# Sparse-attention block: softmax sign convention, deferred normalisation, fp32 probability-value products, and pooled storage for the split activations

A Trainium2 kernel in Tile, reviewed for correctness before it was run.

## The reference

~~~python
import math
import jax, jax.numpy as jnp
from jax import lax
import numpy as np
D_MODEL = 1024
BATCH = 1
SEQ = 512
DEPTH = 2
N_MIXERS = 2
N_HGRN_LAYERS = (DEPTH + 1) // 2
N_DSA_LAYERS = DEPTH // 2
HGRN_EXPAND = 128
HGRN_HEADS = D_MODEL // HGRN_EXPAND
HGRN_DK = HGRN_EXPAND
HGRN_DV = D_MODEL // HGRN_HEADS
HGRN_CHUNK = 32
ATT_HEADS = 16
ATT_HEAD_DIM = D_MODEL // ATT_HEADS
ATT_KV_HEADS = 2
ATT_GROUP = ATT_HEADS // ATT_KV_HEADS
IDX_HEADS = 8
IDX_HEAD_DIM = 64
TOPK_MAX = 256
Q_BLOCK = 128
DSA_SPLITS = (ATT_HEADS * ATT_HEAD_DIM, ATT_KV_HEADS * ATT_HEAD_DIM, ATT_KV_HEADS * ATT_HEAD_DIM,
              IDX_HEADS * IDX_HEAD_DIM, IDX_HEAD_DIM, IDX_HEADS)
DSA_IN_WIDTH = sum(DSA_SPLITS)
REL_BUCKETS = 32
REL_MAX_DIST = 128
D_FF = 2816
CONV_WIDTH = 3
EPS = 1e-6
NEG_BIG = -1e30
TINY = 1e-30
kernel_name = "hybrid_hgrn2_dsa_convffn_trunk"
def rms_norm(x, gain):
    xf = x.astype(jnp.float32)
    y = xf * lax.rsqrt(jnp.mean(xf * xf, axis=-1, keepdims=True) + EPS)
    return (y * gain.astype(jnp.float32)).astype(x.dtype)
def hgrn2_mixer(x, w_in, w_out, gate_norm, lower_bound):
    B, L, _ = x.shape
    n_chunks = L // HGRN_CHUNK
    proj = x @ w_in
    q, f, i, g = jnp.split(proj, 4, axis=-1)
    f32 = f.astype(jnp.float32)
    lb = lower_bound.astype(jnp.float32)
    forget = lb + (1.0 - lb) * jax.nn.sigmoid(f32)
    log_f = jnp.log(jnp.maximum(forget, TINY))
    k = (1.0 - lb) * jax.nn.sigmoid(-f32)
    def to_chunks(t, d):
        t = t.astype(jnp.float32).reshape(B, n_chunks, HGRN_CHUNK, HGRN_HEADS, d)
        return t.transpose(1, 0, 3, 2, 4)
    qc, kc, ic, gc = to_chunks(q, HGRN_DK), to_chunks(k, HGRN_DK), to_chunks(i, HGRN_DV), to_chunks(log_f, HGRN_DK)
    causal = jnp.tril(jnp.ones((HGRN_CHUNK, HGRN_CHUNK), dtype=bool))[None, None, :, :, None]
    def step(S, inp):
        qb, kb, ib, gb = inp
        b = jnp.cumsum(gb, axis=2)
        diff = b[:, :, :, None, :] - b[:, :, None, :, :]
        decay = jnp.where(causal, jnp.exp(jnp.where(causal, diff, 0.0)), 0.0)
        scores = jnp.einsum('bhtd,bhsd,bhtsd->bhts', qb, kb, decay)
        o = jnp.einsum('bhts,bhsv->bhtv', scores, ib) + jnp.einsum('bhtd,bhdv->bhtv', qb * jnp.exp(b), S)
        b_last = b[:, :, -1:, :]
        S_new = jnp.exp(b_last[:, :, 0, :])[..., None] * S + jnp.einsum('bhsd,bhsv->bhdv', kb * jnp.exp(b_last - b), ib)
        return S_new, o
    S0 = jnp.zeros((B, HGRN_HEADS, HGRN_DK, HGRN_DV), jnp.float32)
    _, o = lax.scan(step, S0, (qc, kc, ic, gc))
    o = o.transpose(1, 0, 3, 2, 4).reshape(B, L, HGRN_HEADS, HGRN_DV)
    o = o * lax.rsqrt(jnp.mean(o * o, axis=-1, keepdims=True) + EPS) * gate_norm.astype(jnp.float32)
    o = o * jax.nn.silu(g.astype(jnp.float32)).reshape(B, L, HGRN_HEADS, HGRN_DV)
    return o.reshape(B, L, D_MODEL).astype(x.dtype) @ w_out
def t5_causal_bucket(rel):
    n = jnp.maximum(rel, 0)
    max_exact = REL_BUCKETS // 2
    nf = jnp.maximum(n, max_exact).astype(jnp.float32)
    large = max_exact + (jnp.log(nf / max_exact) / math.log(REL_MAX_DIST / max_exact)
                         * (REL_BUCKETS - max_exact)).astype(jnp.int32)
    large = jnp.minimum(large, REL_BUCKETS - 1)
    return jnp.where(n < max_exact, n, large)
def dsa_mixer(x, w_in, w_out, rel_bias):
    B, L, _ = x.shape
    top_k = min(TOPK_MAX, L // 4)
    n_blocks = L // Q_BLOCK
    proj = x @ w_in
    cuts = np.cumsum(DSA_SPLITS)[:-1].tolist()
    q, k, v, q_idx, k_idx, w_idx = jnp.split(proj, cuts, axis=-1)
    q = q.reshape(B, L, ATT_KV_HEADS, ATT_GROUP, ATT_HEAD_DIM)
    q_idx = q_idx.reshape(B, L, IDX_HEADS, IDX_HEAD_DIM)
    w_idx = w_idx * (IDX_HEADS ** -0.5 * IDX_HEAD_DIM ** -0.5)
    def blockify(t):
        return jnp.moveaxis(t.reshape(B, n_blocks, Q_BLOCK, *t.shape[2:]), 1, 0)
    key_pos = jnp.arange(L, dtype=jnp.int32)
    starts = jnp.arange(n_blocks, dtype=jnp.int32) * Q_BLOCK
    def one_block(args):
        qb, qib, wb, start = args
        q_pos = start + jnp.arange(Q_BLOCK, dtype=jnp.int32)
        dots = jnp.einsum('bthd,bsd->bths', qib, k_idx).astype(jnp.float32)
        scores = jnp.einsum('bths,bth->bts', jax.nn.relu(dots), wb.astype(jnp.float32))
        admissible = key_pos[None, :] <= q_pos[:, None]
        scores = jnp.where(admissible[None], scores, NEG_BIG)
        _, sel = lax.top_k(scores, top_k)
        k_sel = jax.vmap(lambda kk, ii: kk[ii])(k, sel).reshape(B, Q_BLOCK, top_k, ATT_KV_HEADS, ATT_HEAD_DIM)
        v_sel = jax.vmap(lambda vv, ii: vv[ii])(v, sel).reshape(B, Q_BLOCK, top_k, ATT_KV_HEADS, ATT_HEAD_DIM)
        logits = jnp.einsum('btkgd,btskd->btkgs', qb, k_sel).astype(jnp.float32) * (ATT_HEAD_DIM ** -0.5)
        rel = q_pos[None, :, None] - sel
        bias = rel_bias.astype(jnp.float32)[t5_causal_bucket(rel)]
        bias = bias.reshape(B, Q_BLOCK, top_k, ATT_KV_HEADS, ATT_GROUP).transpose(0, 1, 3, 4, 2)
        valid = (rel >= 0)[:, :, None, None, :]
        logits = jnp.where(valid, logits + bias, NEG_BIG)
        probs = jax.nn.softmax(logits, axis=-1)
        out = jnp.einsum('btkgs,btskd->btkgd', probs, v_sel.astype(jnp.float32))
        return out.reshape(B, Q_BLOCK, D_MODEL).astype(x.dtype)
    out = lax.map(one_block, (blockify(q), blockify(q_idx), blockify(w_idx), starts))
    out = jnp.moveaxis(out, 0, 1).reshape(B, L, D_MODEL)
    return out @ w_out
def conv_ffn(x, w_up, conv_w, conv_b, w_down):
    h = x @ w_up
    C = h.shape[-1]
    h = lax.conv_general_dilated(h, conv_w[:, None, :].astype(h.dtype), window_strides=(1,),
                                 padding=[(CONV_WIDTH - 1, 0)],
                                 dimension_numbers=('NWC', 'WIO', 'NWC'),
                                 feature_group_count=C) + conv_b
    gate, up = jnp.split(h, 2, axis=-1)
    return (jax.nn.silu(gate) * up) @ w_down
def setup_inputs(seed: int = 0) -> dict:
    key = jax.random.key(seed)
    ks = jax.random.split(key, 16)
    D = D_MODEL
    def dense(k, shape, fan_in):
        return jax.random.normal(k, shape, jnp.float32) * fan_in ** -0.5
    return {
        "x": jax.random.normal(ks[0], (BATCH, SEQ, D), jnp.float32),
        "attn_norm": 1.0 + 0.05 * jax.random.normal(ks[1], (DEPTH, D), jnp.float32),
        "ffn_norm": 1.0 + 0.05 * jax.random.normal(ks[2], (DEPTH, D), jnp.float32),
        "hgrn_w_in": dense(ks[3], (N_HGRN_LAYERS, D, 4 * D), D),
        "hgrn_w_out": dense(ks[4], (N_HGRN_LAYERS, D, D), D),
        "hgrn_gate_norm": 1.0 + 0.05 * jax.random.normal(ks[5], (N_HGRN_LAYERS, HGRN_DV), jnp.float32),
        "hgrn_lower_bounds": 0.1 * jax.random.normal(ks[6], (N_HGRN_LAYERS, D), jnp.float32),
        "dsa_w_in": dense(ks[7], (N_DSA_LAYERS, D, DSA_IN_WIDTH), D),
        "dsa_w_out": dense(ks[8], (N_DSA_LAYERS, D, D), D),
        "rel_bias": 0.1 * jax.random.normal(ks[9], (REL_BUCKETS, ATT_HEADS), jnp.float32),
        "ffn_w_up": dense(ks[10], (DEPTH, D, 2 * D_FF), D),
        "ffn_conv_w": dense(ks[11], (DEPTH, CONV_WIDTH, 2 * D_FF), CONV_WIDTH),
        "ffn_conv_b": 0.01 * jax.random.normal(ks[12], (DEPTH, 2 * D_FF), jnp.float32),
        "ffn_w_down": dense(ks[13], (DEPTH, D_FF, D), D_FF),
        "final_norm": 1.0 + 0.05 * jax.random.normal(ks[14], (D,), jnp.float32),
    }
def reference(x, attn_norm, ffn_norm, hgrn_w_in, hgrn_w_out, hgrn_gate_norm, hgrn_lower_bounds,
              dsa_w_in, dsa_w_out, rel_bias, ffn_w_up, ffn_conv_w, ffn_conv_b, ffn_w_down, final_norm):
    lb_soft = jax.nn.softmax(hgrn_lower_bounds.astype(jnp.float32), axis=0)
    lower_bounds = jnp.cumsum(lb_soft, axis=0) - lb_soft[0]
    h = x
    for layer in range(DEPTH):
        j = layer // N_MIXERS
        hn = rms_norm(h, attn_norm[layer])
        if layer % N_MIXERS == 0:
            mix = hgrn2_mixer(hn, hgrn_w_in[j], hgrn_w_out[j], hgrn_gate_norm[j], lower_bounds[j])
        else:
            mix = dsa_mixer(hn, dsa_w_in[j], dsa_w_out[j], rel_bias)
        h = h + mix
        h = h + conv_ffn(rms_norm(h, ffn_norm[layer]), ffn_w_up[layer], ffn_conv_w[layer],
                         ffn_conv_b[layer], ffn_w_down[layer])
    return rms_norm(h, final_norm)
_drawn_inputs = setup_inputs
def setup_inputs(seed=0):
    import zlib
    import numpy as np
    out = dict(_drawn_inputs(seed))
    spreads = {}
    factors = {'rel_bias': 5.201, 'ffn_conv_b': 4.448}
    for name, (base, spread) in spreads.items():
        noise = np.random.default_rng([zlib.crc32(name.encode()), seed]).standard_normal(out[name].shape)
        drawn = base * np.exp(spread * noise) if base else spread * noise
        out[name] = __import__('jax').numpy.asarray(drawn.astype(out[name].dtype))
    for name, factor in factors.items():
        out[name] = (out[name] * factor).astype(out[name].dtype)
    return out
~~~

## The kernel before

This version passed the check below.

Parts that the change does not touch are left out, as marked.

~~~python
from contextlib import ExitStack
import concourse.bass as bass
import concourse.tile as tile
from concourse import mybir
from concourse._compat import with_exitstack
from concourse.masks import make_identity
F32 = mybir.dt.float32
F32R = mybir.dt.float32r
BF16 = mybir.dt.bfloat16
U8 = mybir.dt.uint8
AF = mybir.ActivationFunctionType
ALU = mybir.AluOpType
PSUM = bass.MemoryType.PSUM
DRAM = bass.MemoryType.DRAM
P = 128
D = 1024
T = 512
KB = D // P
TT = T // P
EPS = 1e-6
NEG = -1e30
TINY = 1e-30
DFF = 2816
FB = DFF // P
NH = 8
AH = 16
BAND = 384
LEVELS = (4, 8, 16)
REL_BUCKETS = 32
REL_MAX = 128
START, RATE, LEV = 3.8, 0.55, 1.25
@with_exitstack
def trunk(ctx: ExitStack, tc: tile.TileContext, xT, vecs, convs, hgrn_w_in, hgrn_w_out, dsa_w_in, dsa_w_out,
          rel_bias, ffn_w_up, ffn_w_down, c_masks, c_onehot, out, dbg=None, stop=99):
    nc = tc.nc
    dbg = dbg or {}
    ctx.enter_context(tc.manual_schedule(engines={mybir.EngineType.PE}))
    const = ctx.enter_context(tc.tile_pool(name="const", bufs=1))
    wraw = ctx.enter_context(tc.tile_pool(name="wraw", bufs=3))
    wsp = ctx.enter_context(tc.tile_pool(name="wsp", bufs=3))
    ps = ctx.enter_context(tc.tile_pool(name="ps", bufs=8, space=PSUM))
    dram = ctx.enter_context(tc.tile_pool(name="dram", bufs=1, space=DRAM))
    def bank(name):
        return ps.tile([P, 512], F32, name=name, tag="bank")
    def show(key, ap):
        if key in dbg:
            nc.sync.dma_start(dbg[key], ap)
    xp = ctx.enter_context(tc.tile_pool(name="xp", bufs=1))
    hT = xp.tile([P, KB, T], F32, name="hT")
    xh = xp.tile([P, KB, T], F32R, name="xh")
    xl = xp.tile([P, KB, T], F32R, name="xl")
    nrm = ctx.enter_context(tc.tile_pool(name="nrm", bufs=2))
    cols = const.tile([P, 49], F32, name="cols")
    nc.scalar.dma_start(cols, vecs)
    gn_col = cols[:, 48:49]
    ident = const.tile([P, P], F32, name="ident")
    make_identity(nc, ident)
    convc = const.tile([P, 2, 4, 2 * FB], F32, name="convc")
    ones = const.tile([P, 2], F32, name="ones")
    nc.vector.memset(ones, 1.0)
    warm = const.tile([P, 2], F32, name="warm")
    nc.scalar.activation(warm, ones, AF.Exp)
    half = const.tile([P, 4], F32, name="half")
    nc.gpsimd.memset(half, -0.5)
    ones_r = const.tile([P, P], F32R, name="ones_r")
    nc.vector.memset(ones_r.bitcast(F32), 1.0)
    wb = bank("wb")
    for _ in range(8):
        nc.tensor.matmul(wb, ones_r, ones_r[:, None, :].to_broadcast([P, 4, P]), start=True, stop=True)
    rstd_c = const.tile([P, TT], F32, name="rstd_c")
    rstd_r = const.tile([P, T], F32, name="rstd_r")
    far = const.tile([P, AH], F32, name="far")
    sqa = const.tile([P, T], F32, name="sqa")
    Z = dram.tile([AH, BAND], F32, name="Z")
    def gain(base, k):
        return cols[:, base + k:base + k + 1]
    def late_constants():
        yield 6.0
        raw = wraw.tile([P, 1024], F32, name="wr", tag="wr")
# ... lines 80 to 82 left out
        for i in range(3):
            nc.vector.tensor_copy(pairs[:, i], mk[:, None, i * 64:i * 64 + 64].to_broadcast([P, TT, 64]))
        nc.scalar.dma_start(convc.rearrange("p l w b -> p (l w b)"), convs)
        nc.scalar.dma_start(far, bass.AP(tensor=rel_bias.tensor, offset=rel_bias.offset + (REL_BUCKETS - 1) * AH,
                                         ap=[[0, P], [1, AH]]))
        rb, oneh = raw[:REL_BUCKETS, 1000:1000 + AH], raw[:REL_BUCKETS, 576:576 + BAND]
        nc.scalar.dma_start(rb, rel_bias)
        nc.scalar.dma_start(oneh, c_onehot)
        yield 6.0
        pz = bank("pz")
        nc.tensor.matmul(pz[:AH, :BAND], rb, oneh, start=True, stop=True)
        bz = mk[:AH, :BAND]
        nc.vector.memset(bz, NEG)
        nc.scalar.activation(bz[:, 127:383], pz[:AH, :256][:, ::-1], AF.Copy)
        nc.scalar.dma_start(Z, bz)
    def split_gain(base, k):
        nc.scalar.activation(xh[:, k, :], hT[:, k, :], AF.Copy, scale=gain(base, k))
        nc.vector.scalar_tensor_tensor(xl[:, k, :], hT[:, k, :], gain(base, k), xh[:, k, :].bitcast(F32),
                                       op0=ALU.mult, op1=ALU.subtract)
    lo_engine = [nc.vector]
    def split(dst_h, dst_l, src, lo=nc.vector, hi=None):
        if hi:
            hi.tensor_copy(dst_h, src)
        else:
            nc.scalar.activation(dst_h, src, AF.Copy)
        lo.tensor_tensor(dst_l, src, dst_h.bitcast(F32), op=ALU.subtract)
    def wunit(src, nk, n, first=False, dst=None):
        raw = wraw.tile([P, 1024], F32, name="wr", tag="wr")
# ... lines 111 to 114 left out
        else:
            hi = wsp.tile([P, 1024], F32R, name="whi", tag="whi")
            lo = wsp.tile([P, 1024], F32R, name="wlo", tag="wlo")
        split(hi[:, :nk * n], lo[:, :nk * n], raw[:, :nk * n], lo_engine[0], nc.vector if first else None)
        return (hi[:, :nk * n].rearrange("p (k n) -> p k n", k=nk),
                lo[:, :nk * n].rearrange("p (k n) -> p k n", k=nk))
    def mm3(o, ah, al, bh, bl, start, stop):
        nc.tensor.matmul(o, ah, bh, start=start, stop=False)
        nc.tensor.matmul(o, ah, bl, start=False, stop=False)
        nc.tensor.matmul(o, al, bh, start=False, stop=stop)
    def proj_T(w, c0, n=P, hook=None):
        wh, wl = wunit(w[:, c0:c0 + n], KB, n)
        o = bank("pj")
        for k in range(KB):
            mm3(o[:n], wh[:, k, :], wl[:, k, :], xh[:, k, :], xl[:, k, :], k == 0, k == KB - 1)
            yield 0.65
            if hook and k in hook:
                hook[k]()
        return o
    side, done = [], set()
    def add_side(gen, rate=1.0):
        side.append([gen, rate, 0.0])
    def step(e):
        c = next(e[0], None)
        if c is None:
            side.remove(e)
        else:
            e[2] -= c
    def weave(gen):
        for c in gen:
            for e in list(side):
                e[2] += c * e[1]
                while e in side and e[2] > 0:
                    step(e)
    def drain(until=lambda: False):
        while side and not until():
            step(side[0])
            side.append(side.pop(0)) if side else None
    def square(n, pool=None):
        if n == 0:
            nc.scalar.activation(sqa, hT[:, n, :], AF.Square)
        else:
            sq = pool.tile([P, T], F32, name="sq", tag="tmp", bufs=3) if pool else nrm.tile([P, T], F32, name="sq", bufs=1)
            nc.scalar.activation(sq, hT[:, n, :], AF.Square)
            (nc.gpsimd if pool else nc.vector).tensor_tensor(sqa, sqa, sq, op=ALU.add)
    def after_block(base, n):
        if base is not None:
            split_gain(base, n)
        square(n)
        if base is None:
            add_side(turn_out(n))
    def turn_out(n):
        nc.scalar.activation(hT[:, n, :], hT[:, n, :], AF.Copy, scale=gain(40, n))
        yield 4.0 + 1.2 * (n % 4)
        pt = bank("pt")
        for t in range(TT):
            nc.tensor.transpose(pt[:, t * P:(t + 1) * P], hT[:, n, t * P:(t + 1) * P], ident)
        nc.scalar.activation(hT[:, n, :], pt, AF.Copy)
        yield 0.5
    def norm_chain(wait=3.6):
        norms.append(0)
        yield wait
        pq = bank("pq")
        nc.tensor.matmul(pq, ones_r.bitcast(F32), sqa, start=True, stop=True)
        dg = nrm.tile([P, T], F32, name="sq", bufs=1).rearrange("p (a b) -> p a b", b=P)
        ms = nrm.tile([P, TT], F32, name="ms")
        nc.vector.tensor_tensor(dg, pq.rearrange("p (a b) -> p a b", b=P),
                                ident[:, None, :].to_broadcast([P, TT, P]), op=ALU.mult)
        nc.vector.reduce_sum(ms, dg, axis=mybir.AxisListType.X)
        nc.vector.tensor_scalar(ms, ms, 1.0 / D, EPS, op0=ALU.mult, op1=ALU.add)
        nc.gpsimd.tensor_tensor(rstd_c, ms, half, op=ALU.pow)
        yield 4.2
        pr = bank("pr")
        for t in range(TT):
            nc.tensor.transpose(pr[:, t * P:(t + 1) * P], rstd_c[:, t:t + 1].to_broadcast([P, P]), ident)
        nc.scalar.activation(rstd_r, pr, AF.Copy)
        done.add(f"rows{len(norms)}")
# ... lines 192 to 234 left out
    def leave(hf, n, acc, cs):
        h, s2 = hT[:, 6 + n, cs], nrm.tile([P, T], F32, name="sq", bufs=1)[:, :256]
# ... lines 237 to 254 left out
        ms = nrm.tile([P, TT], F32, name="ms")
# ... lines 256 to 265 left out
    def ffn(l, next_base):
        with tc.tile_pool(name=f"ff{l}", bufs=1) as fp, tc.tile_pool(name=f"fw{l}", bufs=2) as fw:
            ah = fp.tile([P, FB, T], F32R, name="ah")
            al = fp.tile([P, FB, T], F32R, name="al")
            ub = [fp.tile([P, T + 2], F32, name=f"ub{i}") for i in range(4)]
            for u in ub:
                nc.gpsimd.memset(u[:, 0:2], 0.0)
            def conv(o, b, i):
                u = ub[i]
                nc.vector.tensor_tensor(u[:, 2:], o, rows(), op=ALU.mult)
                c = fw.tile([P, T], F32, name="c", bufs=4)
# ... lines 277 to 307 left out
    hg = sh.enter_context(tc.tile_pool(name="hg", bufs=1))
    hw = sh.enter_context(tc.tile_pool(name="hw", bufs=2))
    masks = hg.tile([P, len(LEVELS), P], U8, name="masks")
    pairs = hg.tile([P, 3, TT, 64], U8, name="pairs")
    vN = hg.tile([P, TT, D], F32, name="vN")
    oh = hg.tile([P, NH, T], F32R, name="oh")
    ol = hg.tile([P, NH, T], F32R, name="ol")
    lb_e = hg.tile([P, NH], F32, name="lb_e")
    lb = hg.tile([P, NH], F32, name="lb")
    omlb = hg.tile([P, NH], F32, name="omlb")
    lbr = hg.tile([P, NH], F32, name="lbr")
# ... lines 319 to 366 left out
    def fq(h):
        hs = slice(h, h + 1)
        pf = yield from proj_T(w_in, D + h * P)
        f = hw.tile([P, T], F32, name="f", bufs=3)
        k = hw.tile([P, T], F32, name="k", bufs=3)
        def forget():
            fr = hw.tile([P, T], F32, name="fr", tag="tmp", bufs=3)
# ... lines 374 to 382 left out
        q = hw.tile([P, T], F32, name="q", bufs=3)
        nc.vector.tensor_tensor(q, pq, rows(), op=ALU.mult)
        heads[h] = [q, f, k]
    def gate(h):
        pg = yield from proj_T(w_in, 3 * D + h * P)
        g = hw.tile([P, T], F32, name="g")
        nc.vector.tensor_tensor(g, pg, rows(), op=ALU.mult)
        gs = hw.tile([P, T], F32, name="gs", tag="tmp", bufs=3)
# ... lines 391 to 393 left out
    def recur(h):
        q, f, k = heads[h]
        Sd = hw.tile([P, TT, P], F32, name="Sd")
        S1 = hw.tile([P, 2, P], F32, name="S1")
        S2 = hw.tile([P, 2, 256], F32, name="S2")
        qf = hw.tile([P, T], F32, name="qf")
        nc.vector.tensor_tensor(qf, q, f, op=ALU.mult)
        w = [hw.tile([P, T], F32, name=f"w{i}", tag="tmp", bufs=3) for i in range(3)]
        q2, k2, f2 = (a.rearrange("p (n two) -> p n two", two=2) for a in (qf, k, f))
        q4, k4 = (a.rearrange("p (n four) -> p n four", four=4) for a in (qf, k))
        ftree = hw.tile([P, T], F32, name="ftree")
# ... lines 405 to 430 left out
        for i, n in enumerate((512, 512, 256)):
            wh = hw.tile([P, n], F32R, name=f"wh{i}", bufs=1)
            wl = hw.tile([P, n], F32R, name=f"wl{i}", bufs=1)
# ... lines 434 to 452 left out
        while m < T:
# ... lines 454 to 474 left out
            if m in (16, 32):
                kc = hw.tile([P, 256], F32, name="kc")
                nc.scalar.activation(kc.rearrange("p (n m) -> p n m", m=2 * m),
                                     k.rearrange("p (n two m) -> p n two m", two=2, m=2 * m)[:, :, 0, :], AF.Copy)
            if m in LEVELS:
                nc.vector.copy_predicated(
                    Sd, masks[:, LEVELS.index(m), None, :].to_broadcast([P, TT, P]), plv)
            elif m < 128:
                n = P // (2 * m)
                for r in range(P // m):
                    tl, s0 = r // n, r % n * 2 * m
                    nc.scalar.activation(Sd[s0:s0 + m, tl::2, s0 + m:s0 + 2 * m],
                                         plv[r * m:(r + 1) * m, :2, r * m:(r + 1) * m], AF.Copy)
            elif m == 128:
                nc.scalar.activation(S1, plv[:, :2], AF.Copy)
            else:
                nc.scalar.activation(S2, pl.rearrange("p (a b) -> p a b", b=256), AF.Copy)
            m *= 2
        yield 0
        po = bank("po")
        hs = slice(h * P, (h + 1) * P)
        for t in range(TT):
            for s in range(t + 1):
# ... lines 498 to 501 left out
                else:
                    st = S2[:, s, (t - 2) * P:(t - 1) * P]
                nc.tensor.matmul(po[:, t * P:(t + 1) * P], st, vN[:, s, hs], start=s == 0, stop=s == t)
            yield 0.22 * (t + 1)
        sq = hw.tile([P, P], F32, name="sqo")
        so = hw.tile([P, TT], F32, name="so")
        for t in range(TT):
            nc.scalar.activation(sq, po[:, t * P:(t + 1) * P], AF.Square, accum_out=so[:, t:t + 1])
        nc.gpsimd.tensor_scalar(so, so, 1.0 / P, EPS, op0=ALU.mult, op1=ALU.add)
        ro = hw.tile([P, TT], F32, name="ro")
        nc.gpsimd.tensor_tensor(ro, so, half, op=ALU.pow)
        y = hw.tile([P, TT, P], F32, name="y")
        for t in range(TT):
            nc.scalar.activation(y[:, t, :], po[:, t * P:(t + 1) * P], AF.Copy, scale=ro[:, t:t + 1])
        yield 3.0
        while len(heads[h]) < 4:
            yield 0.3
        pt = bank("pt")
        for t in range(TT):
            nc.tensor.transpose(pt[:, t * P:(t + 1) * P], y[:, t, :], ident)
        yield 0.5
        g = heads.pop(h)[3]
        nc.vector.scalar_tensor_tensor(g, pt, gn_col, g, op0=ALU.mult, op1=ALU.mult)
        split(oh[:, h, :], ol[:, h, :], g)
        done.add(h)
    lower_bound()
    weave(values(0))
# ... lines 529 to 539 left out
    def need(k):
        drain(lambda: k in done)
    weave(out_proj(hgrn_w_out[0], KB, oh, ol, 16, need))
    assert not side
    show("oh", oh.bitcast(F32))
    sh.close()
    show("h1", hT)
    if stop <= 1:
        return
    ffn(0, 8)
    show("h2", hT)
    if stop <= 2:
        return
    w_in = dsa_w_in[0]
    O_K, O_V, O_QI = D, D + P, D + 2 * P
    O_KI = O_QI + 512
    with ExitStack() as sx:
        ds_ = sx.enter_context(tc.tile_pool(name="ds", bufs=1))
        bias = ds_.tile([P, AH, T], F32, name="bias")
        qh = ds_.tile([P, KB, T], F32R, name="qh")
        ql = ds_.tile([P, KB, T], F32R, name="ql")
        kh = [ds_.tile([P, T], F32R, name=f"kh{i}") for i in range(2)]
        kl = [ds_.tile([P, T], F32R, name=f"kl{i}") for i in range(2)]
        rows2 = (slice(0, 64), slice(64, 128))
        def stack(b, src, lo):
            a, c = qh[:, b, :], ql[:, b, :]
            top_, bot = rows2
            nc.scalar.activation(a[top_], src[top_], AF.Copy)
            nc.scalar.activation(c[bot], src[bot], AF.Copy)
            lo.tensor_tensor(a[bot], src[top_], a[top_].bitcast(F32), op=ALU.subtract)
            lo.tensor_tensor(c[top_], src[bot], c[bot].bitcast(F32), op=ALU.subtract)
        vh = ds_.tile([P, 3, 2, 192], F32R, name="vh")
        vl = ds_.tile([P, 3, 2, 192], F32R, name="vl")
        vf = ds_.tile([P, 3, 2, 192], F32, name="vf")
        sel = [None] + [ds_.tile([P, (t + 1) * P], BF16, name=f"sel{t}") for t in range(1, TT)]
        identb = ds_.tile([P, P], BF16, name="identb")
        wN = ds_.tile([P, TT, 8], F32, name="wN")
        scs = ds_.tile([P, 9 * P], F32, name="scs")
        sc = [None, scs[:, 7 * P:], scs[:, 4 * P:7 * P], scs[:, :4 * P]]
        m8 = ds_.tile([P, TT, 8], F32, name="m8")
        with ExitStack() as sy:
            iy = sx.enter_context(tc.tile_pool(name="iy", bufs=1))
            ix = sy.enter_context(tc.tile_pool(name="ix", bufs=1))
            ki_h = ix.tile([P, T], F32R, name="ki_h")
            ki_l = ix.tile([P, T], F32R, name="ki_l")
            def scaled(o, n=P, c=1.0):
                tmp = iy.tile([P, T], F32, name="tmp")
                if n < P:
                    nc.vector.tensor_tensor(tmp[:n], o[:n], rows()[:n], op=ALU.mult)
                    return tmp
                nc.scalar.activation(tmp[:n], o[:n], AF.Copy, scale=c)
                nc.gpsimd.tensor_tensor(tmp[:n], tmp[:n], rows()[:n], op=ALU.mult)
                return tmp
            kw = []
            def kw_evac(o):
                tmp = scaled(o, 72)
                for r in (slice(0, 64), slice(64, 128)):
                    nc.scalar.activation(ki_h[r], tmp[:64], AF.Copy)
                nc.vector.tensor_tensor(ki_l[:64], tmp[:64], ki_h[:64].bitcast(F32), op=ALU.subtract)
                nc.vector.tensor_tensor(ki_l[64:], tmp[:64], ki_h[:64].bitcast(F32), op=ALU.subtract)
                kw.append(tmp)
            def kw_weights():
                tmp = kw.pop()
                pw = bank("pw")
                for t in range(TT):
                    nc.tensor.transpose(pw[:, t * 72:(t + 1) * 72], tmp[:72, t * P:(t + 1) * P], ident[:72, :72])
                for t in range(TT):
                    nc.vector.tensor_scalar(wN[:, t, :], pw[:, t * 72 + 64:(t + 1) * 72], 8 ** -0.5 * 64 ** -0.5,
                                            rstd_c[:, t:t + 1], op0=ALU.mult, op1=ALU.mult)
            def setup():
                yield 7.0
                nc.vector.tensor_copy(identb, ident)
                for a in (vh.bitcast(F32), vl.bitcast(F32), vf):
                    nc.gpsimd.memset(a, 0.0)
                for h in range(0, AH, 4):
                    back = ix.tile([P, 4, 256], F32, name="back", bufs=2)
                    nc.sync.dma_start(back, bass.AP(tensor=Z.tensor, offset=Z.offset + h * BAND,
                                                    ap=[[1, P], [BAND, 4], [1, 256]]))
                    nc.scalar.activation(bias[:, h:h + 4, :256], far[:, h:h + 4, None].to_broadcast([P, 4, 256]), AF.Copy)
                    nc.scalar.activation(bias[:, h:h + 4, 256:], back[:, :, ::-1], AF.Copy)
                    yield 3.0
            def head_in():
                pk = yield from proj_T(w_in, O_KI, 72)
                for b in range(4):
                    o = yield from proj_T(w_in, O_QI + b * P,
                                          hook=({7: lambda: kw_evac(pk)}, {2: kw_weights}, None, None)[b])
                    lo_engine[0] = nc.gpsimd
                    stack(4 + b, o, nc.vector)
            def dots():
                for t in range(1, TT):
                    w = (t + 1) * P
                    ts_ = slice(t * P, (t + 1) * P)
                    for b in range(4):
                        o = [bank("pi") for _ in range(2)]
                        for r in (slice(0, P), None):
                            for e in range(2):
                                r_ = r or rows2[e]
                                nc.tensor.matmul(o[e][:, :w], (qh, ql)[e][r_, 4 + b, ts_], (ki_h if r else ki_l)[r_, :w],
                                                 start=bool(r), stop=not r)
                        yield 0.22 * (t + 1)
                        for e in range(2):
                            i = 2 * b + e
                            if i == 0:
                                nc.vector.tensor_scalar(sc[t], o[e][:, :w], 0.0, wN[:, t, 0:1],
                                                        op0=ALU.max, op1=ALU.mult)
                            else:
                                r_ = ix.tile([P, T], F32, name="relu", bufs=2)
                                nc.scalar.activation(r_[:, :w], o[e][:, :w], AF.Relu)
                                nc.vector.scalar_tensor_tensor(sc[t], r_[:, :w], wN[:, t, i:i + 1], sc[t],
                                                               op0=ALU.mult, op1=ALU.add)
                    nc.gpsimd.affine_select(sc[t][:, w - P:], sc[t][:, w - P:], pattern=[[-1, P]], base=0,
                                            channel_multiplier=1, compare_op=ALU.is_ge, fill=NEG)
                    done.add(f"sc{t}")
                    if t == 1:
                        add_side(top((1,)), 0.4)
            def top(ts):
                while any(f"sc{t}" not in done for t in ts):
                    yield 0.5
                for r in range(16):
                    for t in ts:
                        nc.vector.max(m8[:, t, :], sc[t])
                    for t in ts:
                        nc.vector.match_replace(sc[t], m8[:, t, :], sc[t], -3e38)
                    yield sum(2 * (0.065 + (t + 1) * P / 960) for t in ts)
                for t in ts:
                    nc.vector.tensor_scalar(sel[t], sc[t], -2e38, NEG, op0=ALU.is_gt, op1=ALU.mult)
                    done.add(f"sel{t}")
                if 3 not in ts:
                    add_side(top((2, 3)), 0.55)
            def k_out(pk):
                tmp = scaled(pk)
                for g in range(2):
                    r, r_ = rows2[g], rows2[1 - g]
                    split(kh[g][r], kl[g][r], tmp[r], nc.gpsimd)
                    nc.scalar.activation(kh[g][r_], kh[g][r].bitcast(F32), AF.Copy)
                    nc.scalar.activation(kl[g][r_], kl[g][r].bitcast(F32), AF.Copy)
            def v_out():
                tmp = kw.pop()
                pt = bank("pt")
                for s in range(TT):
                    nc.tensor.transpose(pt[:, s * P:(s + 1) * P], tmp[:, s * P:(s + 1) * P], ident)
                ptv = pt.rearrange("p (s g c) -> p s g c", s=TT, g=2)
                split(vh[:, :, :, 64:128], vl[:, :, :, 64:128], ptv[:, :3])
                nc.scalar.activation(vf[:, :2, :, 64:128], ptv[:, :2], AF.Copy)
                nc.scalar.activation(vf[:, 2, :, 64:128], ptv[:, 3], AF.Copy)
            def rest_in():
                pk = yield from proj_T(w_in, O_K)
                pv = yield from proj_T(w_in, O_V, hook={3: lambda: k_out(pk)})
                for b in range(KB):
                    lo_engine[0] = nc.vector if b >= 6 else nc.gpsimd
                    o = yield from proj_T(w_in, b * P, hook={3: lambda: kw.append(scaled(pv)), 7: v_out}
                                          if b == 0 else None)
                    tmp = scaled(o, P, 0.125)
                    stack(b, tmp, nc.gpsimd)
                    done.add(f"q{b}")
                done.add("q8")
            add_side(norm_chain())
            add_side(setup())
# ... lines 698 to 700 left out
            for c in rest:
                weave([c])
                if "q1" in done and "sc3" in done:
                    break
        at = sx.enter_context(tc.tile_pool(name="at", bufs=2))
        pth = xh.rearrange("p k t -> p (k t)")
        ptl = xl.rearrange("p k t -> p (k t)")
        p3s = at.tile([P, 1280], F32, name="p3s", bufs=1)
        probs = {}
        def masked(b, e):
            return scs[:, e * T:e * T + T]
        def mask3(b):
            if b < KB and f"m{b}" not in done:
                done.add(f"m{b}")
                for e in range(2):
                    nc.gpsimd.tensor_tensor(masked(b, e), bias[:, 2 * b + e, :], sel[3], op=ALU.add)
        def scores(u):
            hf, b = u
            g = b // 4
            tiles = (2 * hf, 2 * hf + 1)
            if hf == 0:
                pb = [bank("pl") for _ in range(2)]
                ps_ = {(t, e): pb[e][:, t * 256:t * 256 + 256] for t in tiles for e in range(2)}
            else:
                ps_ = {}
            mx = [at.tile([P, 2], F32, name="mx", bufs=6) for e in range(2)]
            L = [[None, None], [None, None]]
            def products(t):
                w = (t + 1) * P
                wp = max(w, 256)
                ts_ = slice(t * P, t * P + P)
                if hf:
                    for e in range(2):
                        ps_[t, e] = bank("pl")
                if t == 3:
                    mask3(b)
                elif t:
                    for e in range(2):
                        nc.tensor.matmul(ps_[t, e][:, :w], identb, sel[t], start=True, stop=False)
                for k_, r in ((kh, None), (kl, rows2)):
                    for e in range(2):
                        r_ = r[e] if r else slice(0, P)
                        nc.tensor.matmul(ps_[t, e][:, :wp], (qh, ql)[e][r_, b, ts_], k_[g][r_, :wp],
                                         start=t in (0, 3) and k_ is kh, stop=k_ is kl)
            def biased(j, t):
                w = (t + 1) * P
                for e in range(2):
                    L[e][j] = at.tile([P, 384 + j * P], F32, name=f"L{j}", bufs=4)
                    nc.vector.tensor_tensor_reduce(L[e][j][:, :w], ps_[t, e][:, :w],
                                                   masked(b, e) if t == 3 else bias[:, 2 * b + e, (3 - t) * P:],
                                                   scale=1.0,
                                                   scalar=-3e38, op0=ALU.add, op1=ALU.max,
                                                   accum_out=mx[e][:, j:j + 1])
            for j, t in enumerate(tiles):
                products(t)
                if hf:
                    biased(j, t)
                yield 1.2 * max(t, 1) / 3
            if hf == 0:
                for j, t in enumerate(tiles):
                    biased(j, t)
            for e in range(2):
                nm = at.tile([P, 2], F32, name="nm", bufs=4)
                sm = at.tile([P, 2], F32, name="sm", bufs=4)
                rs = at.tile([P, 2], F32, name="rs", bufs=4)
                nc.vector.tensor_scalar(nm, mx[e], -1.0, None, op0=ALU.mult)
                for j, t in enumerate(tiles):
                    l = L[e][j][:, :(t + 1) * P]
                    nc.scalar.activation(l, l, AF.Exp, bias=nm[:, j:j + 1], accum_out=sm[:, j:j + 1])
                nc.vector.reciprocal(rs, sm)
                for j, t in enumerate(tiles):
                    l = L[e][j][:, :(t + 1) * P]
                    if t == 3:
                        nc.gpsimd.tensor_tensor(l, l, rs[:, j:j + 1].to_broadcast([P, T]), op=ALU.mult)
                    else:
                        nc.vector.tensor_scalar(l, l, rs[:, j:j + 1], None, op0=ALU.mult)
            probs[u] = L
            if {"sel3", "q8"} <= done:
                later = [c for f, c in units[units.index(u) + 1:] if f]
                mask3(later[0] if later else KB)
        def mixv(u):
            hf, b = u
            kv = b // 4
            L = probs.pop(u)
            ns = 2 * hf + 1
            pf = []
            slots = []
            for e in range(2):
                slot = slots_used[0] % 4 * 768
                slots_used[0] += 1
                slots.append(slot)
                if hf:
                    p3 = p3s[:, 768 + slot // 6:768 + slot // 6 + P]
                else:
                    p3 = p3s[:, e * 384:e * 384 + 384]
                for s0 in range(0, ns + 1, 2):
                    pt = bank("pt")
                    for s in (s0, s0 + 1):
                        for j in range(2):
                            if s < ns or j == 1:
                                c = (s - s0) * 256 + (j * P if s < ns else 0)
                                nc.tensor.transpose(pt[:, c:c + P], L[e][j][:, s * P:(s + 1) * P], ident)
                    n = 256 * min(2, ns - s0)
                    c = slice(slot + s0 * 256, slot + s0 * 256 + n)
                    if hf == 0:
                        nc.scalar.activation(p3, pt[:, :384], AF.Copy)
                    else:
                        split(pth[:, c], ptl[:, c], pt[:, :n])
                        if s0 + 1 == ns:
                            nc.scalar.activation(p3, pt[:, 256:384], AF.Copy)
                    yield 0.4
                pf.append(p3)
            yield None
            o = bank("pav")
            for e in range(2):
                c = slice(64, 192) if e == 0 else slice(0, 128)
                if hf == 0:
                    nc.tensor.matmul(o[:, :256], vf[:, 0, kv, c], pf[e][:, :256], start=e == 0, stop=False)
                    yield 0.43
                else:
                    for s in range(ns):
                        sl = slice(slots[e] + s * 256, slots[e] + s * 256 + 256)
                        mm3(o[:, :256], vh[:, s, kv, c], vl[:, s, kv, c], pth[:, sl], ptl[:, sl],
                            e == 0 and s == 0, False)
                        yield 0.33
                nc.tensor.matmul(o[:, P:256], vf[:, 1 + hf, kv, c], pf[e][:, -P:], start=False, stop=e == 1)
                yield 0.22
            c = slice(hf * 256, hf * 256 + 256)
            split(qh[:, b, c], ql[:, b, c], o[:, :256])
        slots_used = [0]
        units = [(0, b) for b in range(6)]
        for b in range(KB):
            units += [(1, b)] + ([(0, 6 + b)] if b < 2 else [])
        DEPTH = 2
        def attend():
            late = ()
            for i in range(-DEPTH, len(units) + 1):
                if i == 0:
                    yield 5.0
                m = mixv(units[i]) if 0 <= i < len(units) else iter(())
                for c in m:
                    if c is None:
                        break
                    yield c
                if i == len(units) - 1:
                    prefetch()
                if i + DEPTH < len(units):
                    hf, b = units[i + DEPTH]
                    while ("sel3" if hf else "sel1") not in done or f"q{KB if hf else min(b + 2, KB)}" not in done:
                        yield 0.3
                    yield from scores((hf, b))
                yield from late
                late = ()
                if i >= 0 and i < len(units):
                    if units[i][0]:
                        late = m
# ... lines 857 to 859 left out
        def prefetch():
            pre.append(wunit(dsa_w_out[0][:2 * P, :4 * P], 2, 4 * P))
            pre.append(wunit(dsa_w_out[0][2 * P:4 * P, :4 * P], 2, 4 * P))
        att = attend()
        add_side(att, 1.5)
        weave(rest)
        lo_engine[0] = nc.vector
        side[:] = [e for e in side if e[0] is not att]
        weave(att)
        assert not side
        show("oT", qh.bitcast(F32))
        weave(out_proj(dsa_w_out[0], KB, qh, ql, 24, pre=pre))
    show("h3", hT)
    if stop <= 3:
        return
    ffn(1, None)
    drain()
def laid_out(i):
# ... lines 878 to 880 left out
    conv = np.concatenate([i["ffn_conv_w"], i["ffn_conv_b"][:, None]], 1).reshape(-1, P)
    a = {"xT": i["x"][0].T.reshape(KB, P, T).transpose(1, 0, 2), "vecs": np.concatenate(rows).T, "convs": conv.T}
    for n in ("hgrn_w_in", "hgrn_w_out", "dsa_w_in", "dsa_w_out", "rel_bias", "ffn_w_up", "ffn_w_down"):
        a[n] = i[n]
    return {n: np.ascontiguousarray(v) for n, v in a.items()}
def constants():
    import math
    import numpy as np
    i = np.arange(P)
    masks = np.zeros((P, len(LEVELS), P), np.float32)
    for l, m in enumerate(LEVELS):
        s, t = i[:, None] // m, i[None, :] // m
        masks[:, l, :] = (s % 2 == 0) & (t == s + 1)
# ... lines 894 to 902 left out
    onehot = (bucket[None, :] == np.arange(REL_BUCKETS)[:, None]).astype(np.float32)
    return {"c_masks": masks, "c_onehot": onehot}
def kernel(**inputs):
    import numpy as np
    import concourse.bacc as bacc
    from concourse.bass_utils import run_bass_kernel_spmd
    nc = bacc.Bacc("TRN2", target_bir_lowering=False, num_devices=1)
    arrays, args = {}, []
    for name, a in {**laid_out({n: np.asarray(v) for n, v in inputs.items()}), **constants()}.items():
        arrays[f"in_{name}_dram"] = a
        args.append(nc.dram_tensor(f"in_{name}_dram", a.shape, mybir.dt.from_np(a.dtype), kind="ExternalInput").ap())
    args.append(nc.dram_tensor("out_0_dram", (1, T, D), F32, kind="ExternalOutput").ap())
    with tile.TileContext(nc) as tc:
        trunk(tc, *args)
    r = run_bass_kernel_spmd(nc, [arrays], core_ids=[0])
    return r.results[0]["out_0_dram"]
~~~

## The change

The change lets the sparse-attention stage run on fewer instructions. Logits, bias and masks are kept negated, so a running minimum serves directly as the Exp bias. Probabilities stay unnormalised until after the value product, and the reciprocal row sums are transposed beside them and multiplied in once. The probability-value products become plain fp32 matmuls on one `vf` tile. The split activations `xh`/`xl` become four half-size tiles of a rotating pool, whose slots hold the transposed probabilities between the input projections and the output projection.

~~~diff
--- before.py
+++ after.py
@@ -28,8 +28,15 @@
 LEVELS = (4, 8, 16)
 REL_BUCKETS = 32
 REL_MAX = 128
 START, RATE, LEV = 3.8, 0.55, 1.25
+class Halves:
+    def __getitem__(self, at):
+        p, k, c = at
+        n = KB // 2
+        if isinstance(k, slice):
+            return self.tiles[k.start // n][p, k.start % n:k.start % n + k.stop - k.start, c]
+        return self.tiles[k // n][p, k % n, c]
 @with_exitstack
 def trunk(ctx: ExitStack, tc: tile.TileContext, xT, vecs, convs, hgrn_w_in, hgrn_w_out, dsa_w_in, dsa_w_out,
           rel_bias, ffn_w_up, ffn_w_down, c_masks, c_onehot, out, dbg=None, stop=99):
     nc = tc.nc
@@ -46,10 +53,14 @@
         if key in dbg:
             nc.sync.dma_start(dbg[key], ap)
     xp = ctx.enter_context(tc.tile_pool(name="xp", bufs=1))
     hT = xp.tile([P, KB, T], F32, name="hT")
-    xh = xp.tile([P, KB, T], F32R, name="xh")
-    xl = xp.tile([P, KB, T], F32R, name="xl")
+    xs = ctx.enter_context(tc.tile_pool(name="xs", bufs=4))
+    xh, xl = Halves(), Halves()
+    def new_x():
+        for x in (xh, xl):
+            x.tiles = [xs.tile([P, KB // 2, T], F32R, name="x", tag="x") for _ in range(2)]
+    new_x()
     nrm = ctx.enter_context(tc.tile_pool(name="nrm", bufs=2))
     cols = const.tile([P, 49], F32, name="cols")
     nc.scalar.dma_start(cols, vecs)
     gn_col = cols[:, 48:49]
@@ -91,10 +102,10 @@
         yield 6.0
         pz = bank("pz")
         nc.tensor.matmul(pz[:AH, :BAND], rb, oneh, start=True, stop=True)
         bz = mk[:AH, :BAND]
-        nc.vector.memset(bz, NEG)
-        nc.scalar.activation(bz[:, 127:383], pz[:AH, :256][:, ::-1], AF.Copy)
+        nc.vector.memset(bz, -NEG)
+        nc.scalar.activation(bz[:, 127:383], pz[:AH, :256][:, ::-1], AF.Copy, scale=-1.0)
         nc.scalar.dma_start(Z, bz)
     def split_gain(base, k):
         nc.scalar.activation(xh[:, k, :], hT[:, k, :], AF.Copy, scale=gain(base, k))
         nc.vector.scalar_tensor_tensor(xl[:, k, :], hT[:, k, :], gain(base, k), xh[:, k, :].bitcast(F32),
@@ -567,11 +578,9 @@
             nc.scalar.activation(a[top_], src[top_], AF.Copy)
             nc.scalar.activation(c[bot], src[bot], AF.Copy)
             lo.tensor_tensor(a[bot], src[top_], a[top_].bitcast(F32), op=ALU.subtract)
             lo.tensor_tensor(c[top_], src[bot], c[bot].bitcast(F32), op=ALU.subtract)
-        vh = ds_.tile([P, 3, 2, 192], F32R, name="vh")
-        vl = ds_.tile([P, 3, 2, 192], F32R, name="vl")
-        vf = ds_.tile([P, 3, 2, 192], F32, name="vf")
+        vf = ds_.tile([P, TT, 2, 192], F32, name="vf")
         sel = [None] + [ds_.tile([P, (t + 1) * P], BF16, name=f"sel{t}") for t in range(1, TT)]
         identb = ds_.tile([P, P], BF16, name="identb")
         wN = ds_.tile([P, TT, 8], F32, name="wN")
         scs = ds_.tile([P, 9 * P], F32, name="scs")
@@ -608,15 +617,15 @@
                                             rstd_c[:, t:t + 1], op0=ALU.mult, op1=ALU.mult)
             def setup():
                 yield 7.0
                 nc.vector.tensor_copy(identb, ident)
-                for a in (vh.bitcast(F32), vl.bitcast(F32), vf):
-                    nc.gpsimd.memset(a, 0.0)
+                nc.gpsimd.memset(vf, 0.0)
                 for h in range(0, AH, 4):
+                    nc.scalar.activation(bias[:, h:h + 4, :256], far[:, h:h + 4, None].to_broadcast([P, 4, 256]),
+                                         AF.Copy, scale=-1.0)
                     back = ix.tile([P, 4, 256], F32, name="back", bufs=2)
                     nc.sync.dma_start(back, bass.AP(tensor=Z.tensor, offset=Z.offset + h * BAND,
                                                     ap=[[1, P], [BAND, 4], [1, 256]]))
-                    nc.scalar.activation(bias[:, h:h + 4, :256], far[:, h:h + 4, None].to_broadcast([P, 4, 256]), AF.Copy)
                     nc.scalar.activation(bias[:, h:h + 4, 256:], back[:, :, ::-1], AF.Copy)
                     yield 3.0
             def head_in():
                 pk = yield from proj_T(w_in, O_KI, 72)
@@ -630,13 +639,12 @@
                     w = (t + 1) * P
                     ts_ = slice(t * P, (t + 1) * P)
                     for b in range(4):
                         o = [bank("pi") for _ in range(2)]
-                        for r in (slice(0, P), None):
+                        for k_ in (ki_h, ki_l):
                             for e in range(2):
-                                r_ = r or rows2[e]
-                                nc.tensor.matmul(o[e][:, :w], (qh, ql)[e][r_, 4 + b, ts_], (ki_h if r else ki_l)[r_, :w],
-                                                 start=bool(r), stop=not r)
+                                nc.tensor.matmul(o[e][:, :w], (qh, ql)[e][:, 4 + b, ts_], k_[:, :w],
+                                                 start=k_ is ki_h, stop=k_ is ki_l)
                         yield 0.22 * (t + 1)
                         for e in range(2):
                             i = 2 * b + e
                             if i == 0:
@@ -661,9 +669,9 @@
                     for t in ts:
                         nc.vector.match_replace(sc[t], m8[:, t, :], sc[t], -3e38)
                     yield sum(2 * (0.065 + (t + 1) * P / 960) for t in ts)
                 for t in ts:
-                    nc.vector.tensor_scalar(sel[t], sc[t], -2e38, NEG, op0=ALU.is_gt, op1=ALU.mult)
+                    nc.vector.tensor_scalar(sel[t], sc[t], -2e38, -NEG, op0=ALU.is_gt, op1=ALU.mult)
                     done.add(f"sel{t}")
                 if 3 not in ts:
                     add_side(top((2, 3)), 0.55)
             def k_out(pk):
@@ -677,20 +685,17 @@
                 tmp = kw.pop()
                 pt = bank("pt")
                 for s in range(TT):
                     nc.tensor.transpose(pt[:, s * P:(s + 1) * P], tmp[:, s * P:(s + 1) * P], ident)
-                ptv = pt.rearrange("p (s g c) -> p s g c", s=TT, g=2)
-                split(vh[:, :, :, 64:128], vl[:, :, :, 64:128], ptv[:, :3])
-                nc.scalar.activation(vf[:, :2, :, 64:128], ptv[:, :2], AF.Copy)
-                nc.scalar.activation(vf[:, 2, :, 64:128], ptv[:, 3], AF.Copy)
+                nc.scalar.activation(vf[:, :, :, 64:128], pt.rearrange("p (s g c) -> p s g c", s=TT, g=2), AF.Copy)
             def rest_in():
                 pk = yield from proj_T(w_in, O_K)
                 pv = yield from proj_T(w_in, O_V, hook={3: lambda: k_out(pk)})
                 for b in range(KB):
                     lo_engine[0] = nc.vector if b >= 6 else nc.gpsimd
                     o = yield from proj_T(w_in, b * P, hook={3: lambda: kw.append(scaled(pv)), 7: v_out}
                                           if b == 0 else None)
-                    tmp = scaled(o, P, 0.125)
+                    tmp = scaled(o, P, -0.125)
                     stack(b, tmp, nc.gpsimd)
                     done.add(f"q{b}")
                 done.add("q8")
             add_side(norm_chain())
@@ -702,11 +707,8 @@
                 weave([c])
                 if "q1" in done and "sc3" in done:
                     break
         at = sx.enter_context(tc.tile_pool(name="at", bufs=2))
-        pth = xh.rearrange("p k t -> p (k t)")
-        ptl = xl.rearrange("p k t -> p (k t)")
-        p3s = at.tile([P, 1280], F32, name="p3s", bufs=1)
         probs = {}
         def masked(b, e):
             return scs[:, e * T:e * T + T]
         def mask3(b):
@@ -722,9 +724,9 @@
                 pb = [bank("pl") for _ in range(2)]
                 ps_ = {(t, e): pb[e][:, t * 256:t * 256 + 256] for t in tiles for e in range(2)}
             else:
                 ps_ = {}
-            mx = [at.tile([P, 2], F32, name="mx", bufs=6) for e in range(2)]
+            mn = [at.tile([P, 2], F32, name="mn", bufs=6) for e in range(2)]
             L = [[None, None], [None, None]]
             def products(t):
                 w = (t + 1) * P
                 wp = max(w, 256)
@@ -736,107 +738,83 @@
                     mask3(b)
                 elif t:
                     for e in range(2):
                         nc.tensor.matmul(ps_[t, e][:, :w], identb, sel[t], start=True, stop=False)
-                for k_, r in ((kh, None), (kl, rows2)):
+                for k_ in (kh, kl):
                     for e in range(2):
-                        r_ = r[e] if r else slice(0, P)
-                        nc.tensor.matmul(ps_[t, e][:, :wp], (qh, ql)[e][r_, b, ts_], k_[g][r_, :wp],
+                        nc.tensor.matmul(ps_[t, e][:, :wp], (qh, ql)[e][:, b, ts_], k_[g][:, :wp],
                                          start=t in (0, 3) and k_ is kh, stop=k_ is kl)
             def biased(j, t):
                 w = (t + 1) * P
                 for e in range(2):
                     L[e][j] = at.tile([P, 384 + j * P], F32, name=f"L{j}", bufs=4)
                     nc.vector.tensor_tensor_reduce(L[e][j][:, :w], ps_[t, e][:, :w],
                                                    masked(b, e) if t == 3 else bias[:, 2 * b + e, (3 - t) * P:],
                                                    scale=1.0,
-                                                   scalar=-3e38, op0=ALU.add, op1=ALU.max,
-                                                   accum_out=mx[e][:, j:j + 1])
+                                                   scalar=3e38, op0=ALU.add, op1=ALU.min,
+                                                   accum_out=mn[e][:, j:j + 1])
             for j, t in enumerate(tiles):
                 products(t)
                 if hf:
                     biased(j, t)
-                yield 1.2 * max(t, 1) / 3
+                yield (0.47, 0.66, 0.87, 0.92)[t]
             if hf == 0:
                 for j, t in enumerate(tiles):
                     biased(j, t)
+            sm = at.tile([P, 2, 2], F32, name="sm", bufs=4)
+            rs = at.tile([P, 2, 2, 64], F32, name="rs", bufs=4)
             for e in range(2):
-                nm = at.tile([P, 2], F32, name="nm", bufs=4)
-                sm = at.tile([P, 2], F32, name="sm", bufs=4)
-                rs = at.tile([P, 2], F32, name="rs", bufs=4)
-                nc.vector.tensor_scalar(nm, mx[e], -1.0, None, op0=ALU.mult)
                 for j, t in enumerate(tiles):
                     l = L[e][j][:, :(t + 1) * P]
-                    nc.scalar.activation(l, l, AF.Exp, bias=nm[:, j:j + 1], accum_out=sm[:, j:j + 1])
-                nc.vector.reciprocal(rs, sm)
-                for j, t in enumerate(tiles):
-                    l = L[e][j][:, :(t + 1) * P]
-                    if t == 3:
-                        nc.gpsimd.tensor_tensor(l, l, rs[:, j:j + 1].to_broadcast([P, T]), op=ALU.mult)
-                    else:
-                        nc.vector.tensor_scalar(l, l, rs[:, j:j + 1], None, op0=ALU.mult)
-            probs[u] = L
+                    nc.scalar.activation(l, l, AF.Exp, bias=mn[e][:, j:j + 1], scale=-1.0, accum_out=sm[:, j, e:e + 1])
+            nc.vector.reciprocal(rs, sm[:, :, :, None].to_broadcast([P, 2, 2, 64]))
+            probs[u] = L, rs
             if {"sel3", "q8"} <= done:
                 later = [c for f, c in units[units.index(u) + 1:] if f]
                 mask3(later[0] if later else KB)
         def mixv(u):
             hf, b = u
             kv = b // 4
-            L = probs.pop(u)
+            L, rs = probs.pop(u)
             ns = 2 * hf + 1
-            pf = []
-            slots = []
+            n = (ns + 1) * 256
+            px = xs.tile([P, 2, n], F32, name=f"px{hf}", tag="x")
             for e in range(2):
-                slot = slots_used[0] % 4 * 768
-                slots_used[0] += 1
-                slots.append(slot)
-                if hf:
-                    p3 = p3s[:, 768 + slot // 6:768 + slot // 6 + P]
-                else:
-                    p3 = p3s[:, e * 384:e * 384 + 384]
                 for s0 in range(0, ns + 1, 2):
                     pt = bank("pt")
                     for s in (s0, s0 + 1):
                         for j in range(2):
                             if s < ns or j == 1:
                                 c = (s - s0) * 256 + (j * P if s < ns else 0)
                                 nc.tensor.transpose(pt[:, c:c + P], L[e][j][:, s * P:(s + 1) * P], ident)
-                    n = 256 * min(2, ns - s0)
-                    c = slice(slot + s0 * 256, slot + s0 * 256 + n)
-                    if hf == 0:
-                        nc.scalar.activation(p3, pt[:, :384], AF.Copy)
-                    else:
-                        split(pth[:, c], ptl[:, c], pt[:, :n])
-                        if s0 + 1 == ns:
-                            nc.scalar.activation(p3, pt[:, 256:384], AF.Copy)
-                    yield 0.4
-                pf.append(p3)
+                    if s0 + 1 == ns:
+                        nc.tensor.transpose(pt[:, 384:], rs[:, e].rearrange("p a b -> p (a b)"), ident)
+                    nc.scalar.activation(px[:, e, s0 * 256:s0 * 256 + 512], pt, AF.Copy)
+                    yield 0.45
             yield None
             o = bank("pav")
             for e in range(2):
                 c = slice(64, 192) if e == 0 else slice(0, 128)
-                if hf == 0:
-                    nc.tensor.matmul(o[:, :256], vf[:, 0, kv, c], pf[e][:, :256], start=e == 0, stop=False)
+                for s in range(ns):
+                    nc.tensor.matmul(o[:, :256], vf[:, s, kv, c], px[:, e, s * 256:s * 256 + 256],
+                                     start=e == 0 and s == 0, stop=False)
                     yield 0.43
-                else:
-                    for s in range(ns):
-                        sl = slice(slots[e] + s * 256, slots[e] + s * 256 + 256)
-                        mm3(o[:, :256], vh[:, s, kv, c], vl[:, s, kv, c], pth[:, sl], ptl[:, sl],
-                            e == 0 and s == 0, False)
-                        yield 0.33
-                nc.tensor.matmul(o[:, P:256], vf[:, 1 + hf, kv, c], pf[e][:, -P:], start=False, stop=e == 1)
+                nc.tensor.matmul(o[:, P:256], vf[:, ns, kv, c], px[:, e, n - 256:n - P], start=False, stop=e == 1)
                 yield 0.22
             c = slice(hf * 256, hf * 256 + 256)
-            split(qh[:, b, c], ql[:, b, c], o[:, :256])
-        slots_used = [0]
+            on = at.tile([P, 2, P], F32, name="on", bufs=2)
+            nc.vector.tensor_tensor(on, o[:, :256].rearrange("p (a b) -> p a b", b=P), px[:, :, n - P:], op=ALU.mult)
+            split(qh[:, b, c], ql[:, b, c], on.rearrange("p a b -> p (a b)"))
         units = [(0, b) for b in range(6)]
         for b in range(KB):
             units += [(1, b)] + ([(0, 6 + b)] if b < 2 else [])
         DEPTH = 2
         def attend():
             late = ()
             for i in range(-DEPTH, len(units) + 1):
                 if i == 0:
+                    while "q8" not in done:
+                        yield 0.3
                     yield 5.0
                 m = mixv(units[i]) if 0 <= i < len(units) else iter(())
                 for c in m:
                     if c is None:
@@ -867,8 +845,9 @@
         side[:] = [e for e in side if e[0] is not att]
         weave(att)
         assert not side
         show("oT", qh.bitcast(F32))
+        new_x()
         weave(out_proj(dsa_w_out[0], KB, qh, ql, 24, pre=pre))
     show("h3", hT)
     if stop <= 3:
         return
~~~

## The check

The check is the build for the chip, then a run in the instruction-level simulator with its race detector on. The run must end, and the outputs must be finite and agree with the reference within bounds. The ways it can end:

A. it passes
B. a data race: two accesses to the same memory (SBUF, PSUM or DRAM) that nothing orders, a PSUM bank conflict among them
C. a semaphore race: a wait that different increments can meet, or an increment or clear that is not ordered with a wait and can change what the wait sees
D. deadlock or hang: instructions wait on each other for ever, whether the build finds the cycle, the simulator stops, or the run times out
E. NaN or inf turns up in an output or on the way
F. wrong values: finite, but they differ from the reference by more than the check allows
G. a read of memory that was never written or still holds another tile's data, or an access out of bounds
H. the build refuses the kernel: no space, an operand or instruction that the hardware rules do not allow, or a check of the builder such as low-precision accumulation
I. the chip stops the program with an error

## The review, before the run

**Slots of tag "x" (riskiest).** `new_x` makes four tiles of [P, 4, 512], 8 KiB per partition each. `px1` is [P, 2, 1024] F32, also 8 KiB, and `px0` is 4 KiB, so both fit.

The last readers of the old tiles are the `proj_T` matmuls in `rest_in`. `mixv` first runs after `while "q8" not in done`, and "q8" is added after the last projection is traced. No old tile is touched once a `px` exists.

PE order is manual, so slot cycles need counting. A `late` tail holds px(i-1) while px(i) is filled, which makes two live out of four. The consumers of px(i-2) come earlier in PE order. The second `new_x()` follows `assert not side`, and its first writes wait on output projections that need every `px` consumed. No cycle is visible.

**`Halves`.** Integer indices map to `k // 4, k % 4`. Slices work if they stay inside one half and give both bounds. The omitted callers that use slices cannot be checked here, so this place deserves the least trust for the build.

**Other rotation.** `L0`/`L1` have four slots, two per unit. Scores for i+2 follow the transposes of i on PE. `mn` covers three units, while `sm` and `rs` cover four. Each `pt` bank is freed by one ACT copy, and each `pl` bank by `biased`.

**Reciprocal layout.** `sm[:, j, e]` broadcasts into `rs[P, j, e, 64]`. In `mixv`, `rs[:, e]` therefore picks query tile j=e, not head e. Its transpose has head 0 on partitions 0–63, head 1 on 64–127, and queries along columns.

The product `o` has the same layout: columns 64:192 of `vf` put head 0 on the lower half, and 0:128 put head 1 on the upper half. `px[:, :, n - P:]` is then indexed by query tile, exactly as `o` is split by "(a b)". The looping variable is confusing but correct.

**Coverage of `px`.** For hf=0, `pt` columns 0, 128 and 256 receive probabilities and 384 the reciprocals. For hf=1 the first bank is full, and the second has key block 2 for both tiles, key block 3 for tile 3, and the reciprocals. All 512 or 1024 columns are written before use. The final slice `n - 256:n - P` is 256:384 or 768:896, which is the diagonal block, paired with `vf[:, ns]` (1 or 3).

**Signs.** q uses -0.125. `far` and the `pz` copy use scale -1, while `back` is already negated through Z. Fill and `sel` are +1e30. `Exp` with scale=-1 and bias=min(-logit) gives exp(logit-max). Masked entries reach about 1e30 or 2e30, which is finite, and exponentiate to 0. Every row has an admissible key, so the sum is at least about 1 and the reciprocal is finite. Index scores are untouched by the sign change.

**Full-row low products.** `ki_l` is written on both halves, and `kl[g][r_]` is copied from `kl[g][r]`. The stacked hi and lo query rows multiply the duplicated key, adding the previously dropped lo·lo term. No row is unwritten.

**PSUM flags.** In `mixv` only e=0, s=0 starts, and the narrower last matmul lands on columns already written. In the half-0 score bank, t=0 finishes before the `identb` start of t=1. The Trainium skill's PSUM page says such a start clears the written bits of the whole bank but not the data, so the finished group is safe.

**Space.** `vh` and `vl` free 9216 bytes, `p3s` frees 5120, `vf` grows by 1536, `on` takes 2048 and `rs` 4096. The net use falls.

**Overwritten queries.** `split(qh[:, b, c], ...)` follows `scores` of the same unit and touches only that half's columns. The index queries in `qh[:, 4 + b]` keep their earlier order, because the yields of `dots` and `rest_in` are unchanged.

**Builder.** `tensor_tensor_reduce` now accumulates with `ALU.min` from 3e38. It mirrors the earlier max form, but nothing shown confirms its support.

Chances: A 86%, B 1%, C 1%, D 3%, E 1%, F 3%, G 2%, H 3%, I 0%.
Forecast: A

## The result

The version passed the check. It also gave the right result on a Trainium2 chip.

## Which parts matter

Each of these was run through the same check:

- the change without its part at lines 571 to 638 (from `vh = ds_.tile([P, 3, 2, 192], F32R, name="vh")`) of the kernel before: was refused by the build ("AssertionError: activation free size mismatch: AP[0] has 384 elements per partition, AP[1] has 512 elements per partition /   line 709, in trunk: for c in rest: /   line 698, in rest_in: o = yield from proj_T(w_in, b * P, hook={3: lambda: kw.append(scaled(pv)), 7: v_out}")

## Why

**Slots of tag "x".** `xs` has four slots of 8 KiB, and the four tiles of the first `new_x()` hold all of them until the matmuls of the last projection in `rest_in` read them. `px` takes its slot from the same tag, for `hf` = 0 as well. Before the change, `hf` = 0 used `p3s` and could mix while projections were still running.

The new gate `while "q8" not in done:` at `i == 0` puts every `mixv` after the last projection in traced order. Without it, a `mixv` could be traced before the last projection; the holder would then be old x tiles whose last readers are projection matmuls traced later. The waiter would be the copy into `px`, and behind it the PE matmul `vf[:, s, kv, c], px[:, e, ...]`, traced earlier. PE order is manual, so that matmul would stand in front of the projections that free the slot: a cycle (not run).

After the gate, the postponed second part of one unit's `mixv` runs after the next unit's `px` is filled, so two of four slots are live. The second `new_x()` comes after `assert not side`, so the readers of the slots it takes over, the PE value matmuls and the VectorE multiply into `on`, are all traced before its first writes.

**Reciprocals.** `sm[:, j, e:e + 1]` puts query tile first and head second, and `rs` keeps that order with 64 copies. In `rs[:, e]` the loop variable therefore selects a query tile. Its transpose has head 0 on partitions 0–63 and head 1 on 64–127.

The product `o` has the same layout: the zeros in `vf` place head 0 low through columns 64:192 and head 1 high through 0:128. `px[:, :, n - P:]` then lines up tile by tile with `"p (a b) -> p a b"`. Storing `sm` as head, tile would have stayed finite and scaled two of the four head-and-tile blocks with the wrong reciprocals (not run).

**Coverage of `px`.** For `hf` = 0, n is 512, and columns 0, 128 and 256 of `pt` take probabilities and 384 the reciprocals. For `hf` = 1, n is 1024 and the second bank has the same shape of fill. The copy of all 512 columns of `pt` reads nothing unwritten, and `n - 256:n - P` is the diagonal block in both cases.

**Value blocks.** The diagonal block now uses `vf[:, ns]`, with index 1 or 3, so `vf` needs all four key blocks. The run with the old lines 571 to 638 left in place shows the coupling. The old three-block `vf` has 384 elements per partition under the new copy, `pt` has 512, and the build refused. That run stopped before execution, so it says nothing about the sign changes or the full-row `dots` in the same range.

**Signs.** Every term entering a logit is negated: q by `scaled(o, P, -0.125)`, the far bias by `scale=-1.0`, Z by the negated copy and `-NEG` fill, and `sel` by `-NEG`. The reduce is a minimum seeded with 3e38. `Exp` with `scale=-1.0` and that minimum as bias gives exp(logit − max). Masked entries reach at most about 2e30, which is finite and goes to 0. A sign missed on one of these terms would have given finite wrong values; `scale=-1.0` missed on `Exp` would have sent masked entries to inf (not run).

**Full-row low products.** `ki_l` is written in both halves, and `kl[g][r_]` is copied from `kl[g][r]`. The wider contraction reads no unwritten row and adds only the lo·lo term.

**Not settled.** Any callers of `Halves` with slices lie in omitted lines; the pass shows they fit. No run isolates the gate, the reciprocal layout or any single sign.

## On a chip

The Trainium skill's page "ScalarE: Activation LUTs" gives for `Exp` a measured error of up to 165 ULP for inputs in [1,2). For this version the chip run gave the right result for the inputs used.

## The review in hindsight

The forecast of A was right. Two steps decided it. One noted that "`mixv` first runs after `while "q8" not in done`", which closes the slot cycle that the shared tag could otherwise open. The other worked out that `rs[:, e]` "picks query tile j=e, not head e", which looks like an index mistake until `sm`, `px` and `o` are laid side by side.

The doubt about `Halves` and slices could not be closed from the lines shown; the pass closed it. The doubt about the `ALU.min` accumulation was closed by the pass as well.

No step is contradicted by the runs. The review checked that `vf` grew and that the last block uses index 1 or 3; the one partial run exposed a related coupling, the element count of the copy from `pt` into `vf`, which the review did not count.

## What to carry to other kernels

When scratch tiles move into the slots of tiles that are still being read, find the last reader of the old tiles and the line that keeps the first new write behind it, in the order of any engine whose order is fixed. When a sign convention flips, list every term, fill, mask, reduction and activation scale, and check each one. When a tile's shape and the copies into it change together, count elements on both sides: 384 against 512 was enough for the build to refuse.
